# A change to a kernel

A Trainium2 kernel in Tile. Each change is traced through the code before it is run; then its result is given, and at the end why.

## The inputs

From the reference program:

~~~python
D_MODEL = 1024
BATCH = 1
SEQ = 1024
DEPTH = 1
CHUNK = 64
D_MIX = D_MODEL
GDN_HEADS = 4
GDN_HEAD_DIM = 128
GDN_WIDTH = GDN_HEADS * GDN_HEAD_DIM
SC_WIDTH = D_MIX - GDN_WIDTH
SC_GROUPS = 8
GDN_CONV = 4
SC_CONV = 3
D_FF = -(-8 * D_MODEL // (3 * 256)) * 256
RMS_EPS = 1e-6
L2_EPS = 1e-6
Q_OFF = 0
K_OFF = GDN_WIDTH
V_OFF = 2 * GDN_WIDTH
Z_OFF = 3 * GDN_WIDTH
A_OFF = 4 * GDN_WIDTH
BETA_OFF = A_OFF + GDN_HEADS
SCB_OFF = BETA_OFF + GDN_HEADS
SCC_OFF = SCB_OFF + SC_WIDTH
SCH_OFF = SCC_OFF + SC_WIDTH
D_IN = SCH_OFF + SC_WIDTH
kernel_name = "hybrid_gdn_shortconv_adaln_block"
_drawn_inputs = setup_inputs
def setup_inputs(seed: int = 0) -> dict:
    key = jax.random.key(seed)
    ks = jax.random.split(key, 20)
    f32 = jnp.float32
    nrm = lambda k, shape, scale: jax.random.normal(k, shape, f32) * scale
    dt = jnp.exp(jax.random.uniform(ks[8], (DEPTH, GDN_HEADS), f32, math.log(1e-3), math.log(1e-1)))
    return {
        "x": nrm(ks[0], (BATCH, SEQ, D_MODEL), 1.0),
        "c": nrm(ks[1], (BATCH, D_MODEL), 1.0),
        "w_ada": nrm(ks[2], (DEPTH, D_MODEL, 6 * D_MODEL), 0.5 * D_MODEL ** -0.5),
        "b_ada": nrm(ks[3], (DEPTH, 6 * D_MODEL), 0.02),
        "norm1_w": 1.0 + nrm(ks[4], (DEPTH, D_MODEL), 0.02),
        "w_in": nrm(ks[5], (DEPTH, D_MODEL, D_IN), D_MODEL ** -0.5),
        "conv_qkv_w": nrm(ks[6], (DEPTH, GDN_CONV, 3 * GDN_WIDTH), GDN_CONV ** -0.5),
        "A_log": jnp.log(jax.random.uniform(ks[7], (DEPTH, GDN_HEADS), f32, 1.0, 16.0)),
        "dt_bias": dt + jnp.log(-jnp.expm1(-dt)),
        "gdn_norm_w": 1.0 + nrm(ks[9], (DEPTH, GDN_HEAD_DIM), 0.02),
        "conv_short_w": nrm(ks[10], (DEPTH, SC_CONV, SC_WIDTH), SC_CONV ** -0.5),
        "w_out": nrm(ks[11], (DEPTH, D_MIX, D_MODEL), D_MIX ** -0.5),
        "norm2_w": 1.0 + nrm(ks[12], (DEPTH, D_MODEL), 0.02),
        "w_gate": nrm(ks[13], (DEPTH, D_MODEL, D_FF), D_MODEL ** -0.5),
        "w_up": nrm(ks[14], (DEPTH, D_MODEL, D_FF), D_MODEL ** -0.5),
        "w_down": nrm(ks[15], (DEPTH, D_FF, D_MODEL), D_FF ** -0.5),
        "norm_f_w": 1.0 + nrm(ks[16], (D_MODEL,), 0.02),
    }
def setup_inputs(seed=0):
    import zlib
    import numpy as np
    out = dict(_drawn_inputs(seed))
    spreads = {}
    factors = {'norm1_w': 5.691, 'gdn_norm_w': 64.0, 'norm2_w': 53.549, 'norm_f_w': 8.744}
    for name, (base, spread) in spreads.items():
        noise = np.random.default_rng([zlib.crc32(name.encode()), seed]).standard_normal(out[name].shape)
        drawn = base * np.exp(spread * noise) if base else spread * noise
        out[name] = __import__('jax').numpy.asarray(drawn.astype(out[name].dtype))
    for name, factor in factors.items():
        out[name] = (out[name] * factor).astype(out[name].dtype)
    return out
~~~

## The kernel

This version passes the check below. Parts that the changes do not touch are left out, as marked.

~~~python
import threading
from contextlib import ExitStack
import concourse.bass as bass
import concourse.tile as tile
from concourse import mybir
from concourse.masks import make_identity
from concourse._compat import with_exitstack
F32 = mybir.dt.float32
F32R = mybir.dt.float32r
BF16 = mybir.dt.bfloat16
AF = mybir.ActivationFunctionType
ALU = mybir.AluOpType
PSUM = bass.MemoryType.PSUM
DRAM = bass.MemoryType.DRAM
P = 128
HEAT = (4, 12, 20)
DMA_T = (1.8, 0.9)
D = 1024
KB = 8
NT = 8
HT = 512
NF = 22
EPS = 1e-6
MT_Q, MT_K, MT_V = 0, 4, 8
Z_COL = 1536
AB_COL = 2048
SCB_COL = 2056
# ... lines 28 to 42 stand in the diff
STEPSD = STEPS[:4] + (STEPS[5], STEPS[4], STEPS[6])
A_IX = {n: i for i, n in enumerate(("A11", "A12", "S2", "S1", "S4", "S3", "A22"))}
B_IX = {n: i for i, n in enumerate(("T1", "T2", "T3", "T4", "B11", "B21", "B22"))}
# ... lines 46 to 68 left out
):
    nc = tc.nc
    chain, mover = [None], [None]
# ... lines 72 to 86 left out
    PE, DVE, ACT, POOL, SP = (Ordered(n, e) for n, e in (
# ... lines 88 to 94 left out
    def nm(s):
        n_id[0] += 1
        return f"{s}_{n_id[0]}"
    xs, outs = x[0], out[0]
    wada, wout = w_ada[0], w_out[0]
    wgate, wup, wdown = w_gate[0], w_up[0], w_down[0]
    cst = ctx.enter_context(tc.tile_pool(name="cst", bufs=1))
    hp_ = ctx.enter_context(tc.tile_pool(name="hp", bufs=1))
    wst = ctx.enter_context(tc.tile_pool(name="wst", bufs=1))
    psp = ctx.enter_context(tc.tile_pool(name="psp", bufs=1, space=PSUM))
    drp = ctx.enter_context(tc.tile_pool(name="drp", bufs=1, space=DRAM))
# ... lines 106 to 114 left out
    def flat(ap):
        return ap.rearrange("p a b -> p (a b)")
    def bc2(col, n):
        return col.unsqueeze(2).to_broadcast([col.shape[0], col.shape[1], n])
    def bc1(row, n):
        return row.unsqueeze(1).to_broadcast([row.shape[0], n, row.shape[1]])
    y_scr = drp.tile([8, P, D], F32, name="y_scr", tag="y_scr")
    z_scr = drp.tile([4, P, D], F32, name="z_scr", tag="z_scr")
# ... lines 123 to 128 stand in the diff
    ones = ones_r.bitcast(F32)
    POOL.memset(ones, 1.0)
    nhalf = cst.tile([P, 16], F32, name="nhalf", tag="nhalf")
# ... lines 132 to 143 left out
        return wst.tile(list(shape), dtype, name=nm(tag), tag=f"{tag}{i % n}", bufs=1)
# ... lines 145 to 157 left out
    def dma(out, in_):
        SP.dma_start(out=out, in_=in_)
# ... lines 160 to 166 left out
    H = [[None, None] for _ in range(KB)]
    def h_slot(k, hf):
        return hp_.tile([P, 2, HT], F32R, name=nm(f"h{k}_{hf}"), tag=f"H{k}_{hf}")
    def split(raw, hi, lo, eng, hi_eng=ACT):
        cpy(hi_eng, hi, raw)
        eng.tensor_tensor(lo, raw, hi.bitcast(F32), ALU.subtract)
    c_act = cst.tile([P, KB], F32, name="c_act", tag="c_act")
    cols_a = cst.tile([P, 125], F32, name="cols_a", tag="cols_a")
    n1c, bac, n2c, gnc = cols_a[:, 0:8], cols_a[:, 8:56], cols_a[:, 56:64], cols_a[:, 64:65]
# ... lines 176 to 188 left out
    x0 = [xp.tile([P, D], F32, name=nm("x"), tag="x", bufs=8) for _ in range(4)]
# ... lines 190 to 195 left out
        for _ in range(n):
# ... lines 197 to 201 left out
        dg = raw_t([P, 4, P])
# ... lines 203 to 211 left out
    mods = sp.tile([P, 2 * KB], F32, name="mods", tag="mods")
# ... lines 213 to 219 left out
        p1 = rsqrt_pow(rs, st[:, 1:2], 1)
# ... lines 221 to 224 left out
        rs, sq, p0, p1 = norm_rs(t, sp, "n1")
# ... lines 226 to 236 left out
    accs = {m: psp.tile([P, HT], F32, name=nm("acc"), tag=f"b{i}") for i, m in enumerate(heads01)}
# ... lines 238 to 242 left out
        def tile(self, pool, shape, dtype, name, need=()):
            if self.sim.cur is not None:
                self.sim.request(["slot", self, need])
            t0, i = self.slots.pop(0)
            t = pool.tile(list(shape), dtype, name=nm(name), tag=f"{self.tag}{i}", bufs=1)
            self.sim.own(t, self, i, t0)
            return t
        def take(self, ids):
            self.slots = [s for s in self.slots if s[1] not in ids]
    class Sim:
# ... lines 253 to 260 left out
        def res(self, tag, n, ids=None):
            return Res(self, tag, range(n) if ids is None else ids)
        def own(self, t, res, i, t0=0.0):
# ... lines 264 to 266 left out
        def free(self, t):
            res, i = self.owner.pop(t.tensor.name)
            res.slots.append((max([a[4] for a in self.acc.get(t.tensor.name, [])] + [0.0]), i))
            res.slots.sort()
        def spawn(self, fn, prio, *args):
            task = dict(prio=prio, n=len(self.hist), req=["go"], go=threading.Semaphore(0), name=fn.__name__, args=args)
            self.hist[len(self.hist)] = task
            def body():
                task["go"].acquire()
                try:
                    fn(*args)
                    task["req"] = None
                except BaseException as e:
                    task["req"] = ["error", e]
                self.back.release()
            threading.Thread(target=body, daemon=True).start()
            self.tasks.append(task)
# ... lines 284 to 288 left out
        def wait(self, cond):
            if not cond():
                self.request(["wait", cond])
# ... lines 292 to 336 left out
                busy = 0.15 + (0.1 if hasattr(k.get("scale"), "tensor") else 0.0) + big * 0.0007 + (0.19 if "accum_out" in k else 0.0)
# ... lines 338 to 380 left out
        def either(self, ways):
            req = ["op", [[e, self.cost(e, op, a, k), None] for e, op, _, a, k in ways], 0]
            self.request(req)
            eng, _, call, a, k = ways[req[2]]
            ins = call(*a, **k)
            self.chain(eng, ins)
            return ins
# ... lines 388 to 423 left out
        def run(self):
            while True:
# ... lines 426 to 446 left out
                _, t, _, way, task = min((c_ for c_ in cand if c_[3][0] == eng and c_[1] <= t0 + HOLD.get(eng, 0.0)), key=lambda c_: c_[:3])
                outs, ins, busy, lat, table = way[1]
                if table:
# ... lines 450 to 456 stand in the diff
                self.idle.setdefault(eng, []).append((self.t[eng], t, busy, task["name"], "", outs[0].tensor.name))
                self.t[eng] = t + busy
                self.now = max(self.now, t)
# ... lines 460 to 469 left out
    halo = cst.tile([P, 12, 3], F32, name="halo", tag="halo")
    halo_s = cst.tile([P, 4, 2], F32, name="halo_s", tag="halo_s")
# ... lines 472 to 477 left out
    sim = Sim(seq, dict(pe=T_START[0], dve=T_START[1], act=T_START[2], pool=T_START[3], sp=T_START[4]))
    mover[0] = sim
    sim.pipe = PIPE0
    for t, at in [(x0[0], 7.9), (x0[1], 9.4), (x0[2], 11.1), (x0[3], 12.3)] + [(cols_a, 5.0), (nb1, 9.7), (c_act, 4.0), (c_bc, 7.2)]:
# ... lines 482 to 488 stand in the diff
    GP = {t: sim.res(t, 4) for t in ("at", "L", "WQ", "egl", "kt", "Tt", "bk", "nq", "bv")}
    GP.update({t: sim.res(t, 2) for t in ("ss", "nk", "rk", "av", "nav", "so", "ro", "jk")})
    GP.update({t: sim.res(t, 1) for t in ("u", "A", "qs")})
    def bank(res, name):
        return res.tile(psp, [P, HT], F32, name)
    def gt(tag, shape=(P, 4, P), dtype=F32):
        return GP[tag].tile(gp, list(shape), dtype, tag)
    def raw(shape=(P, HT), dtype=F32):
        return raws.tile(wst, list(shape), dtype, "raw")
    free = sim.free
    def ecopy(dst, src):
        sim.either([("act", "copy", nc.scalar.copy, (dst, src), {}), ("dve", "tensor_copy", nc.vector.tensor_copy, (dst, src), {})])
    def escale(dst, src, col):
        sim.either([("act", "activation", nc.scalar.activation, (dst, src, AF.Copy), dict(scale=col)),
                    ("dve", "tensor_scalar", nc.vector.tensor_scalar, (dst, src, col, None, ALU.mult), {})])
# ... lines 504 to 511 stand in the diff
    done = set()
    wa, wr, whl = {}, {}, {}
    def load0():
# ... lines 515 to 551 left out
    def h_make(k, h, ps, first=None):
        hf = hfs.tile(sp, [P, HT], F32, "hf")
# ... lines 554 to 574 left out
    def acc0():
        for _ in range(HEAT[2]):
            mm(heat[:, 0:P], ones, ident)
        for k in range(KB):
# ... lines 579 to 582 left out
            for wi, xi, m in ways:
                if wi:
                    sim.wait(lambda: k in whl)
                if xi:
                    sim.wait(lambda: H[k][0] is not None)
                sl = slice((m // 4 * 2 + m % 4) * P, (m // 4 * 2 + m % 4 + 1) * P)
# ... lines 589 to 592 left out
    def evac_qkv(ps, m, hf):
        a, hd = m // 4, m % 4
        pr = prs.tile(b1p, [P, 515], F32, "pr")
        ecopy(pr[:, 3:515], ps)
        free(ps)
        if hf == 0:
            DVE.memset(pr[:, 0:3], 0.0)
# ... lines 600 to 617 stand in the diff
        dma(ct, consts)
        dma(hv[:, 0:4], A_log[0].partition_broadcast(P))
        dma(hv[:, 4:8], dt_bias[0].partition_broadcast(P))
# ... lines 621 to 628 left out
    def first_evac(m):
        sim.wait(lambda: "cols_b" in done and "b1" in done and ("acc", m) in done)
        evac_qkv(accs[m], m, 0)
    def ab_phase(hf):
        sim.wait(lambda: "wab" in done and H[KB - 1][0] is not None and (hf == 0 or "h1" in done))
        ps = bank(chb, "ab")
# ... lines 635 to 640 stand in the diff
        pt = bank(chb, "abt")
        for i in range(4):
            tr(pt[:, i * P:(i + 1) * P], abT[:, i * P:(i + 1) * P])
        free(abT)
        ptv = v3(pt, 4)
        lo = cst.tile([P, 4, 8], F32, name=nm("ablo"), tag="ablo", bufs=1)
        ab = cst.tile([P, 4, 8], F32, name=nm("ab"), tag="ab", bufs=1)
# ... lines 648 to 700 left out
    def h1_load():
        sim.wait(lambda: "loads0" in done)
# ... lines 703 to 709 left out
        dg = raw((P, 4, P))
        DVE.tensor_tensor(dg, bc1(ident, 4), bc2(rs1, P), ALU.mult)
        ps = bank(chb, "RS")
# ... lines 713 to 718 left out
    def h1_work():
        sim.wait(lambda: "x1" in done)
        while h1_left:
            k = h1_left.pop(0)
            h = h_slot(k, 1)
            hf = hfs.tile(sp, [P, HT], F32, "hf")
# ... lines 725 to 727 left out
            free(hf)
            H[k][1] = h
            if all(H[j][1] is not None for j in range(KB)):
# ... lines 731 to 857 stand in the diff
        DVE.tensor_tensor(x2[t][:, cs], x2[t][:, cs], ps, ALU.add)
        free(ps)
        done.add(("o", t, ch))
    def norm0(t):
        sim.wait(lambda: ("o", t, 0) in done and ("o", t, 1) in done and su and "row" in done and ("g5", 0) in done and ("g5", 1) in done)
# ... lines 863 to 865 left out
        ACT.activation(junk, x2[t], AF.Square, scale=1.0 / 32.0, accum_out=st[:, 0:1])
# ... lines 867 to 870 left out
    gates = {}
    def ada_rows(b, ch, ac=None, get=None):
        if ac is None:
            ac = wst.tile([P, HT], F32, name=nm("aacc"), tag="aacc", bufs=1)
        row = get is None
        get = get or raw
        c0 = b * D + ch * HT
# ... lines 878 to 888 left out
        hl = [raw(dtype=F32R) if row else gt("Tt", (P, HT), F32R) for _ in range(2)]
# ... lines 890 to 892 left out
        ps = bank(chb, "ada")
# ... lines 894 to 899 left out
    def gate5(ch):
        sim.wait(lambda: len(us0) == KB and len(us1) == KB and "row" in done)
        if 5 not in gates:
            g = gates[5] = wst.tile([P, D], F32, name=nm("gate"), tag="gate", bufs=1)
# ... lines 904 to 906 left out
        done.add(("g5", ch))
        if ch:
# ... lines 909 to 921 stand in the diff
                j = (b - 3) * 8 + ch * 4
                diag = wst.tile([P, 4, P], F32, name=nm("diag"), tag="aacc", bufs=1)
# ... lines 924 to 930 left out
        done.add("mods")
    def mod_rows():
# ... lines 933 to 941 stand in the diff
            mm(ps, ones_r, hl[0], True, False)
            mm(ps, ones_r, hl[1], False, True)
# ... lines 944 to 951 left out
    heads = range(4)
# ... lines 953 to 970 left out
    def stage_a(hf, h, dl, T, dec):
        st = sc_[hf]
        sim.wait(lambda: all((x, h, hf) in done for x in "kq") and h in dec)
# ... lines 974 to 1035 left out
    us = {}
    def stage_v(hf, h, T):
        sim.wait(lambda: ("v", h, hf) in done and ("L", hf, h) in done and hf in us)
# ... lines 1039 to 1059 left out
        Tt = gt("Tt")
# ... lines 1061 to 1088 left out
    def gdn(hf):
        sim.wait(lambda: hf in sc_ and "gp" in done and (hf == 0 or ("chain", 0) in done))
# ... lines 1091 to 1106 left out
        us[hf] = u
        sim.wait(lambda: all(("L", hf, h) in done for h in heads))
# ... lines 1109 to 1136 left out
        sim.wait(lambda: all(("q", hf, h) in done for h in heads))
        free(XA)
        free(DD)
        sim.wait(lambda: all(("uw", hf, h) in done for h in heads))
# ... lines 1141 to 1190 left out
        sim.wait(lambda: all(("y", hf, h) in done for h in heads))
        free(u)
        done.add(("gdn", hf))
    zts = {}
    def zload(hf, h):
        sim.wait(lambda: ("z", h, hf) in done)
        zt = zts[h, hf] = gt("Tt", (P, HT))
        dma(zt, z_scr[h, :, hf * HT:(hf + 1) * HT])
    def output(hf, h, T):
        u = us[hf]
        o, nq = u[:, h], T[h]["nq"]
        so, junk, rn = gt("so", (P, 4)), gt("jk", (P, P), BF16), gt("ro", (P, 4))
        for t in range(4):
            ACT.activation(junk, o[:, t, :], AF.Square, accum_out=so[:, t:t + 1])
# ... lines 1205 to 1211 left out
        sim.wait(lambda: (h, hf) in zts)
        zt = zts[h, hf]
        py = bank(chb, "y")
# ... lines 1215 to 1219 left out
        if hf:
            hi, lo = gt("at", (P, HT), F32R), gt("kt", (P, HT), F32R)
            esplit(zt, hi, lo)
            Y[1][h] = (hi, lo)
        else:
            dma(y_scr[h, :, 0:HT], zt)
# ... lines 1226 to 1248 stand in the diff
        dma(r, y_scr[k, :, hf * HT:(hf + 1) * HT])
        hi, lo = take()
# ... lines 1251 to 1262 stand in the diff
        def take():
            sim.wait(lambda: all(("uw", 1, h) in done for h in heads))
            if len(xbd) == 1:
                xbd.append(gp.tile([P, 4, HT], F32R, name="wu", tag="xbd", bufs=1))
            return gt("L", (P, HT), F32R), xbd[1][:, n, :]
        return take
    def take_wq():
        t = gt("WQ", (P, 2, HT), F32R)
        return t[:, 0, :], t[:, 1, :]
    def series(jobs):
        while jobs:
# ... lines 1274 to 1287 stand in the diff
        sim.wait(lambda: ("chain", 1) in done)
        jobs = [(load_y, k, 1, take_wq) for k in KORD[:4]]
        for _ in range(2):
            sim.spawn(series, PR["y0"], jobs)
    pools = {}
    def coordinator():
        nonlocal gp, x2p, b1p
        sim.wait(lambda: "ada0" in done)
        wa_ctx.__exit__(None, None, None)
        b1 = tc.tile_pool(name="b1", bufs=1, side="right", reuse_waits="tile")
        b1p = b1.__enter__()
        for hd in (0, 1):
            qkT[hd, 0] = qks.tile(b1p, [P, 2, HT], F32, "qkT")
        done.add("b1")
        sim.wait(lambda: "h1" in done)
        x_ctx.__exit__(None, None, None)
        s_ctx.__exit__(None, None, None)
        pools["g"] = tc.tile_pool(name="gp", bufs=2, side="left", reuse_waits="tile")
        gp = pools["g"].__enter__()
# ... lines 1307 to 1312 stand in the diff
        b1.__exit__(None, None, None)
        pools["x2"] = tc.tile_pool(name="x2p", bufs=1, side="right", reuse_waits="tile")
        x2p = pools["x2"].__enter__()
        for t in range(NT):
            x2.append(x2p.tile([P, D], F32, name=f"x2_{t}", tag=f"x2_{t}"))
        for t in range(NT):
            sim.wait(lambda: len(us1) + len(us0) > min(5 + t, 12) and (t < 4 or ("g5", 0) in done and ("g5", 1) in done))
            dma(x2[t], xs[t * P:(t + 1) * P, :])
            done.add(("x2", t))
    gp = x2p = b1p = None
    x2 = []
    sim.spawn(setup, PR["setup"])
    sim.spawn(h1_load, PR["h1"])
    for f, key in ((load0, "load0"), (sums0, "sums0"), (xh0, "h0"), (wsplit0, "w0"), (acc0, "acc")):
        sim.spawn(f, (lambda n=key: 0.3 + 0.01 * at_k[n] + PR[n] / 1000) if key in at_k else PR[key])
# ... lines 1328 to 1330 left out
    for hf in range(2):
        sim.spawn(ab_phase, PR["ab"], hf)
        sim.spawn(gdn, PR["chain"], hf)
    for _ in range(2):
        sim.spawn(h1_work, PR["h1"])
# ... lines 1336 to 1341 stand in the diff
    for ch in range(2):
        sim.spawn(gate5, PR["wu"], ch)
    for t in range(4):
# ... lines 1345 to 1349 left out
    def gt(tag, shape=(P, 4, P), bufs=2):
        return gp.tile(list(shape), F32, name=nm(tag), tag=tag + "0", bufs=1)
    pe = seq
    def pmm(o, l, r, s_, e_, more=False):
# ... lines 1354 to 1359 left out
    def norm_stats(t, ch=None):
# ... lines 1361 to 1380 left out
        for ch in chs:
# ... lines 1382 to 1386 left out
    def tr_split(get, srcs, ps, col=None):
        for i, src in enumerate(srcs):
            pe("pe", PE.transpose(ps[:, i * P:(i + 1) * P], src, ident))
        dst = get()
        hi, lo = dst[:, 0, :], dst[:, 1, :]
# ... lines 1392 to 1399 left out
        lo, hi = x2n[i], x2n[4 + i]
# ... lines 1401 to 1407 left out
        for k, ps in zip(ks, banks):
# ... lines 1409 to 1426 left out
        bank = {}
# ... lines 1428 to 1457 left out
        ps = allb.get("o")
        sl = slice((t - 4) * P, (t - 3) * P)
        us = (us0, us1)[ch]
# ... lines 1461 to 1463 left out
        cs = slice(ch * HT, (ch + 1) * HT)
        DVE.tensor_tensor(x2[t][:, cs], x2[t][:, cs], ps, ALU.add)
    def g5_rows():
        for ch in range(2):
# ... lines 1468 to 1474 left out
        for q, src in enumerate((wgate, wup)):
# ... lines 1476 to 1525 left out
    NP = NF // 2
# ... lines 1527 to 1601 left out
    B = {"B11": [H[k][0] for k in range(4)], "B21": [H[k][0] for k in range(4, 8)]}
# ... lines 1603 to 1655 left out
        b, an, bn, first = STEPS[s]
        if first and 0 in q_:
            for q in (0, 1):
                bk[p][q][b] = bank_tile(bk[p][q][b], "acc")
# ... lines 1660 to 1675 left out
            x_, yz = bank_tile(bk[p][0]["Y"], "acc"), bank_tile(bk[p][1]["Y"], "acc")
# ... lines 1677 to 1732 left out
        for (fi, ch), t in bd.items():
# ... lines 1734 to 1736 left out
        t1 = get()
        t2 = wst.tile([P, HT], F32, name=nm("bt"), tag="aacc", bufs=1)
        t4 = cst.tile([P, HT], F32, name=nm("bt"), tag="ct")
# ... lines 1740 to 1747 left out
        last = p == NP - 1
# ... lines 1749 to 1854 left out
        us = []
# ... lines 1856 to 1860 left out
                t = hl_t([P, 2, HT]) if g[0] == "hl" else dp.tile([P, 2, HT], F32R, name=nm("wu"), tag="wu", bufs=8)
# ... lines 1862 to 1967 left out
    raws = {}
# ... lines 1969 to 2010 left out
        b, an, bn, first = STEPSD[s]
        nf = CHUNKS[ci][1]
        sets = ((2, 3, 6, 7), (4, 5, 0, 1))
        if first:
            bd_[b, i] = bank_tile(sets[(ci + (b != "X")) % 2][i], "dn")
        ps = bd_[b, i]
        sl = slice(i * P, (i + 1) * P)
# ... lines 2018 to 2024 left out
        hf, ch = ADDS[an]
        t = 4 * hf + i
        cs = slice(ch * HT, (ch + 1) * HT)
# ... lines 2028 to 2051 left out
        for ch in chs:
# ... lines 2053 to 2060 left out
    slots = [(n, i) for n in range(len(seq_d) - 2) for i in range(4)]
# ... lines 2062 to 2074 left out
        ps = prod_d(ci, s, i)
# ... lines 2076 to 2095 left out
    for _, t in finals:
# ... lines 2097 to 2100 left out
    w, wi = a["w_ada"][0], a["w_in"][0]
# ... lines 2102 to 2128 left out
def kernel(**inputs):
# ... lines 2130 to 2135 left out
    for name in _ARGS:
        a = _np.ascontiguousarray(laid[name])
        arrays[f"in_{name}_dram"] = a
        args.append(nc.dram_tensor(f"in_{name}_dram", a.shape, mybir.dt.from_np(a.dtype), kind="ExternalInput").ap())
    args.append(nc.dram_tensor("out_0_dram", (1, 1024, 1024), F32, kind="ExternalOutput").ap())
# ... lines 2141 to 2144 left out
~~~

## The check

Each version is built for the chip and then run in the instruction-level simulator with its race detector on. The run must end, and the outputs must be finite and agree with the reference within bounds. A version can fail by a data race, a semaphore race, a deadlock, NaN or inf, wrong values, a read of memory that it has not written, or a refusal by the build. The simulator fills memory that was never written with NaN and refuses most reads of bytes that still belong to an earlier tile. Tile gives a tile its slot at its first write; tiles of one tag take their slots in the order in which the code first writes them, while other ready work may be reordered; a deadlock over slots is found when the kernel is built. The race detector takes semaphore waits and drains, with what follows from them, as order. Queue order serves between TensorE's matmuls and transposes, except in the row-tile case below; on another engine it does not order a compute instruction's write after an earlier compute instruction's read, whatever the distance. It also counts as data races, when nothing orders them, two engines on one PSUM bank and 32-partition quadrant, reads included; two matmuls from different row tiles of one tiling mode into one bank and quadrant; and two Pool instructions in which different Q7 cores both read or both write the same 16 partitions, the cores being counted from each operand's start partition. A wait on an engine's compute instruction covers its earlier compute instructions. Most reads of SBUF or PSUM bytes last written under another tensor's name are refused, padding included.

## Change 1, to the kernel above

~~~diff
--- before.py
+++ after.py
@@ -28,15 +28,16 @@
 SCC_COL = 2568
 SCH_COL = 3080
 RAW = 5
-N_FLIGHT = 2
+N_FLIGHT = 3
 T_START = (8.6, 9.7, 12.3, 11.2, 2.9)
 PIPE0 = 8.25
 AHEAD_T = 0.5
 HOLD = dict(pe=0.0, dve=0.12, act=0.12, sp=0.0, pool=0.0)
 MARGIN = dict(pe=0.6)
 BIAS = dict(dve=0.3)
-PR = dict(sums0=0.35, x0=0.1, ada0=0.2, h0=0.3, w0=0.4, acc=0.5, load0=0.0, setup=0.2, hurry=0.5, chain=0, m=1, evac=1.5, a=2, v=2.5, ab=1.2, out=4, h1=1.0, split=3, y0=5, wu=5.5, x2=6, ada=7, fill=9)
-TASKS = "z00 q20 s00 q30 z12 z32 z22 s32 q01 q11 z01 q21 q31 s22 s10 s11 s01".split()
+PR = dict(sums=6, tmake=2.8, sc=2.6, step=0.9, sums0=0.35, x0=0.1, ada0=0.2, h0=0.3, w0=0.4, acc=0.5, load0=0.0, setup=0.2, hurry=0.5, chain=0, m=1, evac=1.5, a=2, v=2.5, ab=1.2, out=4, h1=1.0, split=3, y0=5, wu=5.5, x2=6, ada=7, fill=9)
+Z_T, B_T, C_T, H_T = 12, 16, 20, 24
+PAIRS = [(a + i, b + i) for i in range(4) for a, b in ((Z_T, C_T), (H_T, B_T))]
 CHUNKS = [(0, 4), (4, 4), (8, 3)]
 STEPS = (("X", "A11", "B11", True), ("Y", "A12", "B21", True), ("X", "S2", "T2", False), ("Z", "S1", "T1", True),
          ("X", "S3", "T3", False), ("Z", "S4", "B22", False), ("X", "A22", "T4", False))
@@ -123,6 +124,14 @@
     x2_scr = drp.tile([NT, P, D], F32, name="x2_scr", tag="x2_scr")
     am_scr = drp.tile([NF // 2, 7, P, HT], F32, name="am_scr", tag="am_scr")
     bm_scr = drp.tile([NF // 2, 7, P, HT], F32, name="bm_scr", tag="bm_scr")
+    def scratch(name):
+        return drp.tile([P, HT], F32, name=name, tag=name)
+    s_scr = [{n: scratch(f"s_scr{p}{n}") for n in ("S1", "S2", "S3", "S4")} for p in range(8)]
+    u_scr = [[scratch(f"u_scr{k}_{hf}") for hf in range(2)] for k in range(KB)]
+    t3_scr = [scratch(f"t3_scr{k}") for k in range(4)]
+    p1_scr = [scratch(f"p1_scr{p}") for p in range(8)]
+    p_scr = {(j, hf): scratch(f"p_scr{j}_{hf}") for j in range(B_T, H_T + 4) for hf in range(2)}
+    gate_scr = [scratch(f"gate_scr{ch}") for ch in range(2)]
     ident = cst.tile([P, P], F32, name="ident", tag="ident")
     make_identity(nc, ident)
     ones_r = cst.tile([P, P], F32R, name="ones", tag="ones")
@@ -450,7 +459,7 @@
                     self.table = table
                 if lat is None:
                     run_ = min(n_ for n_ in (ap.ap[-1][1] * 4 for ap in outs + ins))
-                    self.pipe = max(t + DMA_T[0], self.pipe) + outs[0].nbytes() / (150e3 if run_ <= 128 else 290e3 if run_ <= 1024 else 380e3)
+                    self.pipe = max(t + DMA_T[0], self.pipe) + (2 if any(v is outs[0] for v in ins) else 1) * outs[0].nbytes() / (150e3 if run_ <= 128 else 290e3 if run_ <= 1024 else 380e3)
                     end = rd = self.pipe + DMA_T[1]
                 else:
                     end, rd = t + lat, t + busy + 0.1
@@ -482,7 +491,8 @@
         sim.acc[t.tensor.name] = [[0, P, 0, 1 << 30, at, True, None]]
     hfs, was, wrs, whls = sim.res("hf", 2), sim.res("wa", 5), sim.res("wr", 3), sim.res("whl", 2)
     raws, hls = sim.res("raw", RAW), sim.res("hl", 4)
-    prs, cvs, vts, qks = sim.res("pr", 2), sim.res("cv", 2), sim.res("vT", 4), sim.res("qkT", 4)
+    prs, cvs, qks = sim.res("pr", 2), sim.res("cv", 6), sim.res("qkT", 4)
+    wts = sim.res("wt", 0)
     dense, chb = sim.res("b", 3), sim.res("b", 5, (6, 7, 3, 4, 5))
     dense.take((0, 1, 2))
     chb.take((3, 4, 5))
@@ -504,8 +514,12 @@
     def esplit(src, hi, lo):
         ecopy(hi, src)
         DVE.tensor_tensor(lo, src, hi.bitcast(F32), ALU.subtract)
-    def mm(out_, lhsT, rhs, start=True, stop=True):
-        PE.matmul(out_, lhsT, rhs, start=start, stop=stop)
+    def f32(ap):
+        return ap.bitcast(F32)
+    def cv_tile(name="cv"):
+        return cvs.tile(b1p, [P, HT], F32, name)
+    def mm(out_, lhsT, rhs, start=True, stop=True, more=False):
+        PE.matmul(out_, lhsT, rhs, start=start, stop=stop, skip_group_check=more)
     def tr(out_, in_):
         PE.transpose(out_, in_, ident)
     qkT, vT, sc_ = {}, {}, {}
@@ -600,18 +614,18 @@
             DVE.tensor_copy(halo[:, m, :], pr[:, 512:515])
         else:
             DVE.tensor_copy(pr[:, 0:3], halo[:, m, :])
-        cv = cvs.tile(b1p, [P, HT], F32, "cv")
+        cv = cv_tile()
         tap = lambda j: cols_b[:, j * 12 + m:j * 12 + m + 1]
         escale(cv, pr[:, 0:512], tap(0))
         for j in range(1, 4):
             DVE.scalar_tensor_tensor(cv, pr[:, j:j + 512], tap(j), cv, ALU.mult, ALU.add)
         free(pr)
         if a == 2:
-            vT[hd, hf] = vts.tile(b1p, [P, HT], F32, "vT")
-            ACT.activation(vT[hd, hf], cv, AF.Silu)
+            ACT.activation(cv, cv, AF.Silu)
+            vT[hd, hf] = cv
         else:
             ACT.activation(qkT[hd, hf][:, 1 - a, :], cv, AF.Silu)
-        free(cv)
+            free(cv)
         done.add(("qkv"[a], hd, hf))
     def setup():
         sim.wait(lambda: "loads0" in done)
@@ -635,6 +649,7 @@
         for k in range(KB):
             mm(ps, wab[:, k, :], H[k][hf][:, 0, :], k == 0, False)
             mm(ps, wab[:, k, :], H[k][hf][:, 1, :], False, k == KB - 1)
+        done.add(("ab", hf))
         abT = raw()
         ecopy(abT, ps)
         free(ps)
@@ -731,127 +746,270 @@
                 done.add("h1")
     cols_sc = lambda i, j: cols_b[:, 48 + j * 4 + i:48 + j * 4 + i + 1]
     live = [2]
-    sc_pr, sc_cv = {}, {}
-    def ev_c(i):
-        def ev(ps, hf):
-            t = prs.tile(b1p, [P, 515], F32, "ch")
-            if hf == 0:
-                DVE.memset(t[:, 0:2], 0.0)
-            ecopy(t[:, 2:514], ps)
-            free(ps)
-            sc_pr[i, hf] = t
-        return ev
-    def ev_h(i):
-        def ev(ps, hf):
-            sim.wait(lambda: (i, hf) in sc_pr)
-            t = sc_pr[i, hf]
-            if hf == 1:
-                sim.wait(lambda: ("halo", i) in done)
-                DVE.tensor_copy(t[:, 0:2], halo_s[:, i, :])
-            DVE.tensor_tensor(t[:, 2:514], ps, t[:, 2:514], ALU.mult)
-            free(ps)
-            if hf == 0:
-                DVE.tensor_copy(halo_s[:, i, :], t[:, 512:514])
-                done.add(("halo", i))
-            cv = cvs.tile(b1p, [P, HT], F32, "cv")
-            escale(cv, t[:, 0:512], cols_sc(i, 0))
-            for j in (1, 2):
-                DVE.scalar_tensor_tensor(cv, t[:, j:j + 512], cols_sc(i, j), cv, ALU.mult, ALU.add)
-            free(t)
-            sc_cv[i, hf] = cv
-        return ev
-    def ev_b(i):
-        def ev(ps, hf):
-            sim.wait(lambda: (i, hf) in sc_cv)
-            cv = sc_cv[i, hf]
-            DVE.tensor_tensor(cv, ps, cv, ALU.mult)
-            free(ps)
-            dma(y_scr[4 + i, :, hf * HT:(hf + 1) * HT], cv)
-            free(cv)
-            done.add(("sc", i, hf))
-        return ev
-    def ev_z(h):
-        def ev(ps, hf):
-            zs = cvs.tile(b1p, [P, HT], F32, "zs")
-            ACT.activation(zs, ps, AF.Silu)
-            free(ps)
-            dma(z_scr[h, :, hf * HT:(hf + 1) * HT], zs)
-            free(zs)
-            done.add(("z", h, hf))
-        return ev
-    def tiles_of(kind, i, halves):
-        if kind == "q":
-            def start():
-                sim.wait(lambda: "b1" in done)
+    def put(j, hf, t):
+        if j < B_T:
+            dma(z_scr[j - Z_T, :, hf * HT:(hf + 1) * HT], t)
+            done.add(("z", j - Z_T, hf))
+        else:
+            dma(p_scr[j, hf], t)
+            done.add(("p", j, hf))
+        free(t)
+    def ev_first(ps, j):
+        t = cv_tile("ev")
+        if j < B_T:
+            ACT.activation(t, ps, AF.Silu)
+        else:
+            ecopy(t, ps)
+        free(ps)
+        put(j, 0, t)
+    def short(i, hf):
+        sim.wait(lambda: ("p", C_T + i, hf) in done and ("p", H_T + i, hf) in done and (hf == 0 or ("halo", i) in done))
+        t = prs.tile(b1p, [P, 515], F32, "ch")
+        dma(t[:, 2:514], p_scr[C_T + i, hf])
+        cv = cv_tile()
+        dma(cv, p_scr[H_T + i, hf])
+        if hf == 0:
+            DVE.memset(t[:, 0:2], 0.0)
+        else:
+            DVE.tensor_copy(t[:, 0:2], halo_s[:, i, :])
+        DVE.tensor_tensor(t[:, 2:514], t[:, 2:514], cv, ALU.mult)
+        if hf == 0:
+            DVE.tensor_copy(halo_s[:, i, :], t[:, 512:514])
+            done.add(("halo", i))
+        escale(cv, t[:, 0:512], cols_sc(i, 0))
+        for j in (1, 2):
+            DVE.scalar_tensor_tensor(cv, t[:, j:j + 512], cols_sc(i, j), cv, ALU.mult, ALU.add)
+        sim.wait(lambda: ("p", B_T + i, hf) in done)
+        dma(t[:, 0:512], p_scr[B_T + i, hf])
+        DVE.tensor_tensor(cv, t[:, 0:512], cv, ALU.mult)
+        free(t)
+        dma(y_scr[4 + i, :, hf * HT:(hf + 1) * HT], cv)
+        free(cv)
+        done.add(("sc", i, hf))
+    def w_half(j, n):
+        return w_in[j, :, n * HT:(n + 1) * HT]
+    def acc_dma(out, in_):
+        POOL.dma_start(out=out, in_=in_, accum_op=ALU.add, max_dma_last_dim=8192)
+    def weight_sums(ps_):
+        sim.wait(lambda: "loads0" in done)
+        for p in ps_:
+            a, b = PAIRS[p]
+            t = s_scr[p]
+            dma(t["S1"], w_half(b, 0))
+            dma(t["S3"], w_half(a, 0))
+            dma(t["S2"], w_half(a, 0))
+            dma(t["S4"], w_half(a, 1))
+            acc_dma(t["S1"], w_half(b, 1))
+            acc_dma(t["S3"], w_half(b, 0))
+            acc_dma(t["S2"], t["S1"])
+            acc_dma(t["S4"], t["S2"])
+            done.add(("sums", p))
+    def whole_h():
+        for hf in range(2):
+            for k in range(KB):
+                sim.wait(lambda: H[k][hf] is not None and "loads0" in done and (hf == 0 or "h1" in done))
+                dma(u_scr[k][hf], f32(H[k][hf][:, 0]))
+                acc_dma(u_scr[k][hf], f32(H[k][hf][:, 1]))
+                done.add(("u", k, hf))
+    TB = {n: [None] * 4 for n in ("T1", "T2", "T3", "T4")}
+    def t_all():
+        for k in range(4):
+            t_make(k)
+    def t_make(k):
+        sim.wait(lambda: "hf0" in done and "gp" in done and ("ab", 0) in done and ("ab", 1) in done and all(("u", j, hf) in done for j in (k, k + 4) for hf in range(2)))
+        t1, t4 = h_slot(k, 0), h_slot(k + 4, 0)
+        t2 = hp_.tile([P, 2, HT], F32R, name=nm("t2"), tag=f"q{k + 1}") if k < 3 else \
+            wst.tile([P, 2, HT], F32R, name=nm("t2"), tag="gate", bufs=1)
+        c11, c12, c21, c22 = (gt("Tt", (P, HT)) for _ in range(4))
+        for t, j, hf in ((c12, k, 1), (c22, k + 4, 1), (c11, k, 0), (c21, k + 4, 0)):
+            dma(t, u_scr[j][hf])
+        DVE.tensor_tensor(c11, c11, c12, ALU.subtract)
+        DVE.tensor_tensor(c12, c22, c12, ALU.subtract)
+        dma(t3_scr[k], c12)
+        free(c12)
+        done.add(("t3", k))
+        DVE.scalar_tensor_tensor(c22, c22, -1.0, c11, ALU.mult, ALU.subtract)
+        esplit(c11, t1[:, 0], t1[:, 1])
+        free(c11)
+        TB["T1"][k] = t1
+        DVE.scalar_tensor_tensor(c21, c22, -1.0, c21, ALU.mult, ALU.subtract)
+        esplit(c22, t2[:, 0], t2[:, 1])
+        free(c22)
+        TB["T2"][k] = t2
+        esplit(c21, t4[:, 0], t4[:, 1])
+        free(c21)
+        TB["T4"][k] = t4
+    def t3_make(k):
+        sim.wait(lambda: "hf1" in done and ("t3", k) in done)
+        t3 = h_slot(k, 1)
+        r = raw()
+        dma(r, t3_scr[k])
+        esplit(r, t3[:, 0], t3[:, 1])
+        free(r)
+        TB["T3"][k] = t3
+    units, prods, ready_u = [], [], [0]
+    def unit(src, need=None):
+        units.append([src, need, None])
+        return len(units) - 1
+    def prod(src, B_, bank_, first, need=None, before=None, after_=None, loaded=None):
+        prods.append((unit(src, loaded), B_, bank_, first, need, before, after_))
+    held, dst = {}, {}
+    def close_bank(key):
+        return held.pop(key)
+    def q_tile(m, hf):
+        key = ("q", m, hf)
+        def before():
+            sim.wait(lambda: "b1" in done)
+            if (m % 4, hf) not in qkT:
                 live[0] += 1
-                qkT[i, halves[0]] = qks.tile(b1p, [P, 2, HT], F32, "qkT")
-            return [((m0 + i) * P, halves, lambda ps, hf, m=m0 + i: evac_qkv(ps, m, hf), start if m0 == MT_K else None)
-                    for m0 in (MT_K, MT_Q, MT_V)]
-        if kind == "z":
-            return [(Z_COL + i * P, halves, ev_z(i), None)]
-        return [(SCC_COL + i * P, halves, ev_c(i), None), (SCH_COL + i * P, halves, ev_h(i), None),
-                (SCB_COL + i * P, halves, ev_b(i), None)]
-    todo = [(n[0], int(n[1]), (0, 1) if n[2] == "2" else (int(n[2]),)) for n in TASKS]
-    items, in_flight, ready_u = [], [0], [0]
-    def may(kind, halves):
-        return (halves == (0,) or "h1" in done) and (kind != "q" or qks.slots)
+                qkT[m % 4, hf] = qks.tile(b1p, [P, 2, HT], F32, "qkT")
+        prod(w_half(m, 0), lambda k: H[k][hf], key, True, before=before)
+        prod(w_half(m, 1), lambda k: H[4 + k][hf], key, False,
+             after_=lambda: sim.spawn(evac_qkv, PR["evac"], close_bank(key), m, hf))
+    def p1_keep(p):
+        ps = held["c", p]
+        t = cv_tile("p1")
+        ACT.copy(t, ps)
+        done.add(("p1", p))
+        dma(p1_scr[p], t)
+        free(t)
+        done.add(("p1s", p))
+    def first_block(p):
+        a = PAIRS[p][0]
+        return (lambda: prod(w_half(a, 0), lambda k: H[k][0], ("c", p), True, after_=lambda: sim.spawn(p1_keep, PR["step"], p)),
+                lambda: prod(w_half(a, 1), lambda k: H[4 + k][0], ("c", p), False, need=lambda: ("p1", p) in done,
+                             after_=lambda: sim.spawn(ev_first, PR["evac"], close_bank(("c", p)), a)))
+    def seed(p):
+        sim.wait(lambda: ("p1s", p) in done and ("z", p) in started)
+        t = dst["1", p] = cv_tile("d1")
+        dma(t, p1_scr[p])
+        x_ = held["x", p] = bank(dense, "acc")
+        ACT.copy(x_, t)
+        done.add(("seed", p))
+    started = set()
+    def keep_z(p):
+        t = dst["2", p] = cv_tile("d2")
+        ACT.copy(t, held["z", p])
+        done.add(("zc", p))
+    def keep_u(p):
+        ACT.copy(dst["1", p], held["x", p])
+        done.add(("u2", p))
+    def ev_12(p):
+        sim.wait(lambda: ("u2", p) in done)
+        z_, t, a = close_bank(("z", p)), dst["1", p], PAIRS[p][0]
+        DVE.tensor_tensor(t, z_, t, ALU.add)
+        free(z_)
+        if a < B_T:
+            ACT.activation(t, t, AF.Silu)
+        put(a, 1, t)
+    def ev_22(p):
+        t = dst["2", p]
+        DVE.scalar_tensor_tensor(t, held["x", p], -1.0, t, ALU.mult, ALU.subtract)
+        done.add(("c22", p))
+        put(PAIRS[p][1], 1, t)
+    def ev_21(p):
+        t, x_ = cv_tile("d3"), close_bank(("x", p))
+        sim.either([("act", "activation", nc.scalar.activation, (t, x_, AF.Copy), dict(scale=-1.0)),
+                    ("dve", "tensor_scalar", nc.vector.tensor_scalar, (t, x_, -1.0, None, ALU.mult), {})])
+        free(x_)
+        put(PAIRS[p][1], 0, t)
+    def later_block(p):
+        ld = lambda: ("sums", p) in done
+        sets = {n: (lambda k, n=n: TB[n][k]) for n in TB}
+        fr = (lambda n: done.add(("free", n))) if p == len(PAIRS) - 1 else (lambda n: None)
+        s1 = lambda: prod(s_scr[p]["S1"], sets["T1"], ("z", p), True, loaded=ld, before=lambda: started.add(("z", p)),
+                          after_=lambda: (fr("T1"), sim.spawn(keep_z, PR["step"], p)))
+        s2 = lambda: prod(s_scr[p]["S2"], sets["T2"], ("x", p), False, loaded=ld, need=lambda: ("seed", p) in done,
+                          after_=lambda: (fr("T2"), sim.spawn(keep_u, PR["step"], p)))
+        s4 = lambda: prod(s_scr[p]["S4"], lambda k: H[4 + k][1], ("z", p), False, loaded=ld, need=lambda: ("zc", p) in done,
+                          after_=lambda: (fr("B22"), sim.spawn(ev_12, PR["step"], p)))
+        s3 = lambda: prod(s_scr[p]["S3"], sets["T3"], ("x", p), False, loaded=ld, need=lambda: ("u2", p) in done,
+                          after_=lambda: (fr("T3"), sim.spawn(ev_22, PR["step"], p)))
+        s7 = lambda: prod(w_half(PAIRS[p][1], 1), sets["T4"], ("x", p), False, need=lambda: ("c22", p) in done,
+                          after_=lambda: (fr("T4"), sim.spawn(ev_21, PR["step"], p)))
+        return s1, s2, s4, s3, s7
+    def flag(name):
+        prods.append(name)
+    for h_ in (2, 3):
+        for m0 in (MT_K, MT_Q, MT_V):
+            q_tile(m0 + h_, 0)
+    for p_ in range(0, len(PAIRS), 2):
+        f_ = [first_block(p_ + n) for n in range(2)]
+        for n in range(2):
+            f_[0][n]()
+            f_[1][n]()
+    flag("hf0")
+    for h_ in range(4):
+        for m0 in (MT_K, MT_Q, MT_V):
+            q_tile(m0 + h_, 1)
+    flag("hf1")
+    b_ = [later_block(p_) for p_ in range(len(PAIRS))]
+    for p_ in range(len(PAIRS)):
+        if p_ == 0:
+            b_[0][0]()
+        for n in (1, 2, 3):
+            b_[p_][n]()
+        if p_ + 1 < len(PAIRS):
+            b_[p_ + 1][0]()
+        b_[p_][4]()
     def loader():
         sim.wait(lambda: "loads0" in done)
-        while todo:
-            sim.wait(lambda: any(may(kd_, hv_) for kd_, _, hv_ in todo))
-            kind, i, halves = todo.pop(next(n for n, (kd_, _, hv_) in enumerate(todo) if may(kd_, hv_)))
-            for c0, hs, evac, start in tiles_of(kind, i, halves):
-                if start:
-                    start()
-                it = dict(us=[None, None], halves=hs, evac=evac, last=c0)
-                items.append(it)
-                for n in range(2):
-                    sim.wait(lambda: in_flight[0] < N_FLIGHT)
-                    in_flight[0] += 1
-                    r = raw((P, 4, P))
-                    dma(flat(r), w_in[(c0 if c0 < AB_COL else c0 - 8) // P, :, n * HT:(n + 1) * HT])
-                    sim.spawn(split_unit, lambda: PR["hurry"] if ready_u[0] < 2 else PR["split"], it, n, r)
+        for n, (src, need, _) in enumerate(units):
+            if need:
+                sim.wait(need)
+            sim.wait(lambda: in_flight[0] < N_FLIGHT)
+            in_flight[0] += 1
+            r = raw()
+            dma(r, src)
+            sim.spawn(split_unit, lambda: PR["hurry"] if ready_u[0] < 2 else PR["split"], n, r)
         done.add("loaded")
-    def split_unit(it, n, r):
+    in_flight, turn = [0], [0]
+    def split_unit(n, r):
+        sim.wait(lambda: turn[0] == n)
         u = hls.tile(wst, [P, 2, 4, P], F32R, "u")
-        ecopy(u[:, 0], r)
-        DVE.tensor_tensor(u[:, 1], r, u[:, 0].bitcast(F32), ALU.subtract)
+        turn[0] += 1
+        v = u.rearrange("p s k c -> p s (k c)")
+        esplit(r, v[:, 0], v[:, 1])
         free(r)
         in_flight[0] -= 1
-        it["us"][n] = u
+        units[n][2] = u
         ready_u[0] += 1
     def fill():
-        while True:
-            sim.wait(lambda: items or "loaded" in done)
-            if not items:
-                break
-            it = items.pop(0)
-            for hf in it["halves"]:
-                ps = bank(dense, "acc")
-                for k in range(KB):
-                    sim.wait(lambda: H[k][hf] is not None and it["us"][k // 4] is not None)
-                    u = it["us"][k // 4]
-                    if hf == it["halves"][0] and k % 4 == 0:
-                        ready_u[0] -= 1
-                    for n, (wi, xi) in enumerate(((0, 0), (0, 1), (1, 0))):
-                        mm(ps, u[:, wi, k % 4, :], H[k][hf][:, xi, :], k == 0 and n == 0, k == KB - 1 and n == 2)
-                    if not items and "loaded" in done and hf == it["halves"][-1]:
-                        done.add(("hfree", k))
-                    if hf == it["halves"][-1] and k % 4 == 3:
-                        free(u)
-                sim.spawn(it["evac"], PR["evac"], ps, hf)
-            if not any(0 in x["halves"] for x in items) and not any(0 in x[2] for x in todo) and "h0" not in done:
-                done.add("h0")
+        for it in prods:
+            if isinstance(it, str):
+                done.add(it)
+                continue
+            n_, B_, key, first, need, before, after_ = it
+            if before:
+                before()
+            if need:
+                sim.wait(need)
+            if first:
+                held[key] = bank(dense, "acc")
+            ps = held[key]
+            for k in range(4):
+                sim.wait(lambda: B_(k) is not None and units[n_][2] is not None)
+                u, x_ = units[n_][2], B_(k)
+                if k == 0:
+                    ready_u[0] -= 1
+                for n, (wi, xi) in enumerate(((0, 0), (0, 1), (1, 0))):
+                    mm(ps, u[:, wi, k, :], x_[:, xi, :], first and k == 0 and n == 0, k == 3 and n == 2, not first)
+            free(u)
+            if after_:
+                after_()
         done.add("filled")
         for ch, us in ((1, us1), (0, us0)):
-            for i in range(4):
-                ps = bank(dense, "o")
-                sl = slice(i * P, (i + 1) * P)
-                for n, k in enumerate(KORD):
-                    sim.wait(lambda: k in us and k in Y[0])
-                    for m, (yi, ui) in enumerate(((0, 0), (0, 1), (1, 0))):
-                        mm(ps, Y[0][k][yi][:, sl], us[k][ui], n == 0 and m == 0, n == KB - 1 and m == 2)
-                sim.spawn(ev_o, PR["evac"], ps, i, ch)
+            for i_s in ((0, 1, 2), (3,)):
+                bs = {i: bank(dense, "o") for i in i_s}
+                for ks in (KORD0[:7], KORD0[7:]):
+                    for i in i_s:
+                        sl = slice(i * P, (i + 1) * P)
+                        for k in ks:
+                            sim.wait(lambda: k in us and k in Y[0])
+                            for m, (yi, ui) in enumerate(((0, 0), (0, 1), (1, 0))):
+                                mm(bs[i], Y[0][k][yi][:, sl], us[k][ui], k == KORD0[0] and m == 0, k == KORD0[7] and m == 2)
+                        if k == KORD0[7]:
+                            sim.spawn(ev_o, PR["evac"], bs[i], i, ch)
     def ev_o(ps, t, ch):
         cs = slice(ch * HT, (ch + 1) * HT)
         sim.wait(lambda: ("x2", t) in done)
@@ -909,13 +1067,15 @@
             free(ac)
     def ada():
         sim.wait(lambda: 1 in sc_)
-        g = wst.tile([P, D], F32, name=nm("gate"), tag="gate", bufs=1)
-        dma(g, b_ada[0, 2 * D:3 * D].partition_broadcast(P))
         for ch in range(2):
             ps = ada_rows(2, ch)
-            DVE.tensor_tensor(g[:, ch * HT:(ch + 1) * HT], g[:, ch * HT:(ch + 1) * HT], ps, ALU.add)
+            g = raw()
+            dma(g, b_ada[0, 2 * D + ch * HT:2 * D + (ch + 1) * HT].partition_broadcast(P))
+            DVE.tensor_tensor(g, g, ps, ALU.add)
             free(ps)
-        gates[2] = g
+            dma(gate_scr[ch], g)
+            free(g)
+            done.add(("gate", ch))
         for b in (3, 4):
             for ch in range(2):
                 ps = ada_rows(b, ch)
@@ -933,9 +1093,9 @@
         sim.wait(lambda: "mods" in done and ("gdn", 1) in done)
         su.append(gt("u", (P, 2, D)))
         for ch in range(2):
-            dg = raw((P, 4, P))
+            dg = gt("Tt")
             DVE.tensor_tensor(dg, bc1(ident, 4), bc2(s2c[:, 4 * ch:4 * ch + 4], P), ALU.mult)
-            hl = [raw(dtype=F32R) for _ in range(2)]
+            hl = [gt("Tt", (P, HT), F32R) for _ in range(2)]
             esplit(flat(dg), hl[0], hl[1])
             free(dg)
             ps = bank(chb, "row")
@@ -1226,23 +1386,34 @@
         free(zt)
         done.add(("y", hf, h))
     KORD = [4, 5, 6, 7, 0, 1, 2, 3]
+    KORD0 = list(range(KB))
     us0, us1 = {}, {}
     Y = [{}, {}]
     def slot_pair(k, hf):
         s = h_slot(k, hf)
         return s[:, 0, :], s[:, 1, :]
     def w_unit(k, ch, take, out_):
-        r = raw()
+        if ("row", ch) not in gates:
+            gates["row", ch] = None
+            t = raw()
+            dma(t, gate_scr[ch])
+            gates["row", ch] = t
+        sim.wait(lambda: gates["row", ch] is not None)
+        gate = gates["row", ch]
+        hi, lo = take()
+        sim.wait(lambda: wts.slots or raws.slots)
+        r = wts.tile(gp, (P, HT), F32, "wt") if wts.slots else raw()
         cs = slice(ch * HT, (ch + 1) * HT)
         dma(r, wout[k * P:(k + 1) * P, cs])
         if k < 4:
-            DVE.scalar_tensor_tensor(r, r, gnc, gates[2][:, cs], ALU.mult, ALU.mult)
+            DVE.scalar_tensor_tensor(r, r, gnc, gate, ALU.mult, ALU.mult)
         else:
-            DVE.tensor_tensor(r, r, gates[2][:, cs], ALU.mult)
-        hi, lo = take()
+            DVE.tensor_tensor(r, r, gate, ALU.mult)
         esplit(r, hi, lo)
         free(r)
         out_[k] = (hi, lo)
+        if len(out_) == KB:
+            free(gate)
     def load_y(k, hf, take):
         sim.wait(lambda: ("sc", k - 4, hf) in done or k < 4 and ("y", hf, k) in done)
         r = raw()
@@ -1251,12 +1422,19 @@
         esplit(r, hi, lo)
         free(r)
         Y[hf][k] = (hi, lo)
-    def wait_slot(flag, k, hf):
+    def wait_slot(flag_, k, hf):
         def take():
-            sim.wait(lambda: flag in done)
+            sim.wait(lambda: flag_ in done)
             return slot_pair(k, hf)
         return take
+    def take_q(i):
+        def take():
+            sim.wait(lambda: ("free", "T2") in done)
+            t = hp_.tile([P, 2, HT], F32R, name=nm("yq"), tag=f"q{i + 1}")
+            return t[:, 0, :], t[:, 1, :]
+        return take
     def take_hl():
+        sim.wait(lambda: turn[0] == len(units))
         t = hls.tile(wst, [P, 2, HT], F32R, "wu")
         return t[:, 0, :], t[:, 1, :]
     def take_lx(n):
@@ -1274,14 +1452,15 @@
             job = jobs.pop(0)
             job[0](*job[1:])
     def y0():
-        sim.wait(lambda: "h0" in done and all(("y", 0, h) in done for h in heads) and all(("sc", i, 0) in done for i in range(4)))
-        jobs = [(load_y, k, 0, wait_slot("h0", k, 0)) for k in KORD]
+        sim.wait(lambda: ("free", "T1") in done and all(("y", 0, h) in done for h in heads))
+        homes = [wait_slot(("free", "T1"), n, 0) for n in range(4)] + [take_q(i) for i in range(3)] + [wait_slot(("free", "T4"), 4, 0)]
+        jobs = [(load_y, k, 0, homes[n]) for n, k in enumerate(KORD0)]
         for _ in range(2):
             sim.spawn(series, PR["y0"], jobs)
     def w_out_units():
-        sim.wait(lambda: 2 in gates and "loaded" in done and len(Y[0]) > 5)
-        jobs = [(w_unit, k, 1, take_lx(n) if n < 4 else take_hl, us1) for n, k in enumerate(KORD)]
-        jobs += [(w_unit, k, 0, wait_slot(("hfree", n), n, 1), us0) for n, k in enumerate(KORD)]
+        sim.wait(lambda: "mods" in done)
+        jobs = [(w_unit, k, 1, take_lx(n) if n < 4 else take_hl, us1) for n, k in enumerate(KORD0)]
+        jobs += [(w_unit, k, 0, wait_slot(("free", "T3" if k < 4 else "B22"), k, 1), us0) for k in KORD0]
         for _ in range(4):
             sim.spawn(series, PR["wu"], jobs)
     def y1():
@@ -1307,6 +1486,7 @@
         xbd.append(gp.tile([P, 16, P], F32, name="xbd", tag="xbd", bufs=1))
         for i in range(2):
             POOL.memset(xbd[0][:, 8 * i:8 * i + 8, :], 0.0)
+        wts.slots.append((0.0, 0))
         done.add("gp")
         sim.wait(lambda: "filled" in done and live[0] == 0 and all(("vt", 1, h) in done for h in heads) and
                  all(("sc", i, hf) in done and ("z", i, hf) in done for i in range(4) for hf in range(2)))
@@ -1336,6 +1516,17 @@
     sim.spawn(loader, PR["split"])
     sim.spawn(fill, PR["fill"])
     sim.spawn(ada, PR["ada"])
+    sim.spawn(whole_h, PR["sums"])
+    for n in range(2):
+        sim.spawn(weight_sums, PR["sums"], range(n, len(PAIRS), 2))
+    sim.spawn(t_all, PR["tmake"])
+    for k_ in range(4):
+        sim.spawn(t3_make, PR["tmake"], k_)
+    for p_ in range(len(PAIRS)):
+        sim.spawn(seed, PR["step"], p_)
+    for i_ in range(4):
+        for hf in range(2):
+            sim.spawn(short, PR["sc"], i_, hf)
     sim.spawn(coordinator, PR["x2"])
     for f in (y0, w_out_units, y1, mod_rows):
         sim.spawn(f, PR["y0"])
~~~

### Trace

**Step 1. Hunks in order.**
- Constants: `N_FLIGHT` 3, new `PR` keys, `PAIRS` of weight tiles.
- DRAM scratch tiles `s_scr`, `u_scr`, `t3_scr`, `p1_scr`, `p_scr`, `gate_scr`.
- Scheduler model: DMA cost doubled where an input is the output.
- `cvs` 2 to 6, `vts` removed, `wts` begins with no slot.
- `mm` gains `skip_group_check`; v results stay in `cv`; `ab_phase` adds `("ab", hf)`.
- The large hunk: two-by-two block products with seven multiplications, on dense banks 0 to 2, reusing `H{k}_0`, `H{k}_1`, `q1` to `q3`, `gate`.
- `ada` and `w_unit` pass the gate through DRAM; `mod_rows` takes `Tt`; Y homes, flags and spawns change.

**Step 2. Weight indices.** The old load used `(c0 if c0 < AB_COL else c0 - 8) // P`. Z gives 1536/128 = 12, B gives 2048/128 = 16, C 2560/128 = 20, H 3072/128 = 24. These equal `Z_T, B_T, C_T, H_T`. `PAIRS` covers 12 to 27 once each, and `p_scr` has keys 16 to 27. Tiles 0 to 11 go through `q_tile`, heads 0 and 1 of half 0 through `acc0`. Coverage is complete.

**Step 3. Is the algebra right, given that the sums only add?** Let A11, A12 be the halves of tile a and A21, A22 those of tile b; B11, B12 are the first four H blocks at both halves, B21, B22 the last four. The DMAs give S1 = A21+A22, S3 = A11+A21, S2 = A11+S1, S4 = A12+S2. That is the usual scheme with row b negated, S1 and S2 also negated.
`t_make` gives t1 = B11−B12, t3 = B22−B12, t2 = −B22−t1, t4 = −t2−B21. The stored t1 and t2 are the negatives of the usual ones, so S1·t1 and S2·t2 have the usual sign; t3 and t4 are as usual.
With x = P1 + S2·t2, `ev_12` forms S1·t1 + S4·B22 + x, the wanted C12. After s3, `ev_22` computes −x − S1·t1, and row b is negated, so it is C22. After `s7` adds A22·t4, `ev_21` writes −x, which is C21. Signs agree.

**Step 4. Accumulating on a bank that ACT seeded.** `ACT.copy(x_, t)` writes P1, then s2 runs with `first` False, hence `start=False` throughout. The Trainium skill's PSUM page says that engine writes leave the bits alone, and a matmul adds only where a bit is set. Are they set? Dense banks 0 to 2 held `accs` and then `[P, HT]` accumulators; each of their `mm` calls covers 512 columns and 128 partitions, so these users left all bits set. For pair 0, z takes one bank and x another, both used by earlier full tiles. The seed survives and is added to.

**Step 5. Reading partial sums.** `p1_keep` copies `held["c", p]`, and the second product has `need=lambda: ("p1", p) in done`. `keep_z` precedes s4 through `("zc", p)`, `keep_u` precedes s3 through `("u2", p)`, and `ev_22` precedes s7 through `("c22", p)`. `ev_12` itself waits for u2 before using `dst["1", p]`. Tile adds the actual semaphores.

**Step 6. Three banks.** First blocks run p, p+1, p, p+1 and hold two. In the later loop pair 0 holds z0, x0. Then s1 of pair 1 wants z1 and seed(1) wants x1, while x0 lives until `ev_21`. That is x0, z1, x1, with z0 freed by `ev_12(0)`. If seed(1) grabs the third bank early, z1 waits for z0, whose release needs only s4 and u2, both already issued. The middle pairs repeat this; the last has no successor. No cycle.

**Step 7. Six `cv` slots.** v results hold four per half. Half 0 leaves two for `p1_keep` and `ev_first`, which drain by DMA. With four half-1 values held, pair 0's d1 and d2 fill the rest; could d3 starve for ever? The half-1 values are consumed by `stage_v(1, h)`, whose printed waits are on q, k, v and the chain, not on the later products, so slots return. A `short` holds a `cv` only after a `pr`, and `prs` has two, so shorts hold at most two while waiting for B. Pairs in flight then have four: d1 freed in `ev_12`, d2 in `ev_22`. The q evacuations that also need `pr` precede every C result a short waits for, and free it without waiting for later work. No cycle shows.

**Step 8. Reuse of H.** t1 and t4 take `H{k}_0`, `H{k+4}_0` after `"hf0"`, both `("ab", …)` flags and all four `("u", …)`: fill, ab and `whole_h` have then issued their reads. T3 takes `H{k}_1` after `"hf1"`, and `("t3", k)` implies the same flags. B22 stays in H[4+k][1] until its flag. The Y homes are H0 to H3 after T1, q1 to q3 after T2, H4_0 after T4: eight. `us0` follows T3 for k<4 and B22 otherwise. `gate` is next taken by `gate5`, which waits for all `us`.

**Step 9. `Tt` and raw.** `t_make` takes four `Tt` one after another; `zload` and `merge` take the same tag. Could partial holdings lock? `t_make` itself runs serially through `t_all`; where `zload` is spawned is left out, so the cycle can be neither shown nor excluded. Raw has five: two gate rows plus two `load_y` waiting for homes leave one for the loader, and one suffices for fill to reach T2 and T4. `w_unit` calls `take()` before its raw, so it does not hold one while waiting. `ada` releases its raws before `mods`.

**Step 10. Units and frees.** `split_unit` goes by `turn[0] == n`, so `hls` slots follow fill's order; `take_hl` waits for `turn[0] == len(units)`. `free(gate)` fires only when all eight `out_` entries exist. In the output loop three banks start at k 0, stop at k 7, then one follows. `b1` closes after every sc, z and vt, which follow every `cv` user.

**Step 11. First writes.** `short` fills columns 2 to 513 by DMA and 0 to 1 by memset or halo; column 514 is never read. Each accumulate DMA follows a plain write of the same scratch, and Tile tracks both. The DMA page ties accumulation to GpSimd, and `acc_dma` uses POOL. `f32(H…)` keeps source and destination dtypes equal, so no cast arises.

**Step 12. Space.** `vts` 4 plus `cv` 2 becomes `cv` 6, which is equal. `wt` adds 2 KiB in `gp`. Whether `q1` to `q3` already exist in `hp_` is left out, so no total can be formed.

**Step 13. Weighing.** No printed line fails. The riskiest access is the matmul onto the seeded x bank, closed by full-width earlier writes to dense banks. What remains is a slot deadlock over `Tt`, `cv` or raw, then space. The forecast is a pass, with deadlock the likeliest alternative.

Verdict before the run: it passes the check (chance of passing: 74 in 100).

### Result

The version read memory that it had not written, or went out of bounds.

~~~text
RuntimeError: Attempt to read data for sbuf tensor Tt_650_3432 (id: 543) accessed memory that's potentially conflicting with
  - Tt_590_3159 (line 256, id: 497)
~~~

## Trying a fix

The message says that a read of `Tt_650_3432` met bytes last written as `Tt_590_3159`, so `Tt_650` was read before its own write. The printed place that allows this is `zload`: `zt = zts[h, hf] = gt("Tt", (P, HT))` publishes the tile before `dma(zt, z_scr[...])` is issued. `output` waits only for `(h, hf) in zts`, and a DMA request yields to other tasks, so the likely multiply of `zt` can be traced before the load. The change sets this off through its many SP transfers (`s_scr`, `u_scr`, `p_scr`), which likely hold the load back. A repair can publish after the DMA is issued. `w_unit` already does so with `gates["row", ch] = t`; the other new tiles shared between tasks are guarded by flags set after their writes.

~~~diff
--- before.py
+++ after.py
@@ -1355,6 +1355,7 @@
     def zload(hf, h):
         sim.wait(lambda: ("z", h, hf) in done)
-        zt = zts[h, hf] = gt("Tt", (P, HT))
+        zt = gt("Tt", (P, HT))
         dma(zt, z_scr[h, :, hf * HT:(hf + 1) * HT])
+        zts[h, hf] = zt
     def output(hf, h, T):
         u = us[hf]
~~~

With the entry made after the DMA, every read of `zt` in `output` follows the load in program order, and Tile adds the wait. No slot or byte is added, and `zload` needs nothing from `output` once it holds its slot, so no new cycle arises. The risks are that the early read sits in a left-out user of `Tt`, or that the stopped run hid a later fault in the output products or in space. Chance of passing: 77 in 100.

The patched version passed the check.

The run confirms that setting the `zts` entry after the DMA is issued removes the refusal; the patched version was not run on a chip. It cures the fault and gives up no part of the change. That SP traffic delayed the load remains a guess. The printed lines of `output` read `zt` in `esplit(zt, hi, lo)` and in the DMA to `y_scr`; which read met the refusal, and whether a left-out line reads it earlier, is not shown. `g = gates[5] = wst.tile(...)` in `gate5` also publishes before its write; what lines 904 to 906 do is not shown.

## Why change 1 failed

The rule comes from the message and the check: a read must follow the tile's own write. Before the change nothing forbade the early read; timing likely protected it. In `TASKS`, `z00` stood first, `z12 z32 z22` fifth to seventh and `z01` eleventh of 17. A chip would be harmed (not run): Tile cannot order a read behind a write emitted later, so stale bytes would enter y.

The trace in hindsight. Step 9 fell short. It asked of `zload` only whether slots could lock, and set the question aside because the spawn is left out. It did not ask when `zts` becomes visible. Step 11 listed first writes but never took up `Tt`, silently assuming that a tile found in a dictionary had been written. The printed code gave the warning: the wait tests the name alone, and `either` shows an operation passing through `self.request(req)`. Comparing with `done.add(("seed", p))`, set after the writes, exposes the difference.

Step 13 said "No printed line fails", though the assignment in `zload` was printed. The lock that it feared is not what the message reports, and the patched version built without one.

To carry over. When a change delays a producer in a kernel built from cooperating tasks, check every wait on a dictionary key: if the key alone lets a reader go on, it must be set after the write that the reader needs is issued, not when the tile is taken. A key set earlier is safe where each reader also waits for a flag set after that write, as with `dst["1", p]` and the seed and u2 flags.
